# Adaptive-norm transformer block: dilated attention, pooled branch, gated mixing and feed-forward

A Trainium2 kernel in Tile, and a series of changes to it. Each change is traced through the code, then its result is given.

The kernel works on 2048 prompt tokens and 8 sample tokens in two chunks; `mm3` forms each dense product from three TensorE matmuls per 128-row slice over high and low F32R parts. `after_qk` applies the rotary step and the head norm to a query or key piece, splits it into high and low parts in `ohl`, and stores it in the DRAM tiles `qst` and `kst`. `Feed.load` brings one head's query and key columns back as `qt` and `kt`, and `batch` forms scores with two matmuls per unit, adds the mask, exponentiates, transposes and multiplies by value rows. `merger` combines the three dilation groups through their row maxima and sums, and gates, output projection and feed-forward follow. TensorE follows program order under `manual_schedule` with the `Order` generators interleaving its work, and semaphores derived from tile accesses order the other engines and the DMAs.

## The inputs

The reference program's inputs, by name, type and shape:

~~~text
x_prompt: float32 [1, 2048, 1024]
x_sample: float32 [8, 1, 1024]
cache_k_w128: float32 [1, 8, 128, 4, 64]
cache_v_w128: float32 [1, 8, 128, 4, 64]
cache_k_w512: float32 [1, 8, 512, 4, 64]
cache_v_w512: float32 [1, 8, 512, 4, 64]
cache_k_w2048: float32 [1, 8, 2048, 4, 64]
cache_v_w2048: float32 [1, 8, 2048, 4, 64]
state_pool: float32 [1, 8, 15, 512]
c_prompt: float32 [1, 1024]
c_sample: float32 [8, 1024]
norm1_g: float32 [1, 1024]
norm2_g: float32 [1, 1024]
w_ada: float32 [1, 1024, 6144]
b_ada: float32 [1, 6144]
w_in: float32 [1, 1024, 4864]
q_norm_g: float32 [1, 64]
k_norm_g: float32 [1, 64]
w_pool_grp: float32 [1, 4, 128, 128]
pool_scale: float32 [1, 512]
w_pool_br: float32 [1, 512, 1024]
w_attn_br: float32 [1, 256, 1024]
w_out: float32 [1, 1024, 1024]
w_up: float32 [1, 1024, 4096]
w_down: float32 [1, 4096, 1024]
~~~

## The kernel

This version passes the check below. Parts that the changes do not touch are left out, as marked.

~~~python
from contextlib import ExitStack
import numpy as np
import concourse.bass as bass
import concourse.tile as tile
from concourse import mybir
F32 = mybir.dt.float32
F32R = mybir.dt.float32r
AF = mybir.ActivationFunctionType
ALU = mybir.AluOpType
AX = mybir.AxisListType
PSUM = bass.MemoryType.PSUM
DRAM = bass.MemoryType.DRAM
P = 128
D = 1024
KD = 8
SEQ = 2048
NS = 8
T = SEQ + NS
PW = 512
DFF = 4096
EPS = 1e-6
DILS = (1, 4, 16)
KEEP = (128, 512, 2048)
NEG = -1.0e30
DEPTH = 1
HS_AT = 6500
ADA_GAP = 3600
DEPTH_O = 1
R1 = 2
BRS = (
# ... lines 31 to 35 left out
DEPTH_P = 2
GAP_E = 3000
GAP_B = 1500
GAP_W = 3400
LAT_T = 6000.0
LAT_O = 3800.0
VWAIT = 3000.0
LAT_M = 9000.0
PERIOD = 4300.0
PERIOD1 = 4200.0
PERIOD2 = 3600.0
PRIO = 400
CPACK = (("cT", (8, 9)), ("bada", (48,)), ("gn", (2, 8)), ("ident", (128,)), ("ones", (128,)), ("hones", (128,)),
         ("mask", (256,)), ("qkg", (2, 2)), ("psc", (4,)), ("icnt", (4, 16)), ("stT", (4, 8, 15)), ("fold", (9,)),
         ("sel", (16,)), ("par", (2,)))
CPW = sum(int(np.prod(s)) for _, s in CPACK)
HALVES = (
# ... lines 53 to 55 left out
BASE = (0, 1032)
class Order:
    def __init__(self):
        self.now = 0.0
        self.procs = []
        self.busy = False
    def spent(self, ns):
        self.now += ns
    def spawn(self, gen, delay=0.0):
        p = [self.now + delay, gen]
        self.procs.append(p)
        self.poll()
        return p
    def poll(self):
        if self.busy:
            return
        self.busy = True
        again = True
        while again:
            again = False
            for p in list(self.procs):
                if p in self.procs and p[0] <= self.now:
                    again = self.step(p) or again
        self.busy = False
    def step(self, p):
        try:
            w = next(p[1])
            p[0] = self.now + w
            return w == 0
        except StopIteration:
            self.procs.remove(p)
            return False
    def drain(self, p=None):
        while self.procs and (p is None or p in self.procs):
            self.now = max(self.now, min(q[0] for q in self.procs))
            self.poll()
def body(tc, I, O):
    with tc.manual_schedule(engines={mybir.EngineType.PE}):
        emit(tc, I, O)
def emit(tc, I, O):
    nc = tc.nc
    V, S, G, PE, SP = nc.vector, nc.scalar, nc.gpsimd, nc.tensor, nc.sync
    top = ExitStack()
    od = Order()
    def pool(stack, name, bufs=1, space=None, side=None):
        kw = {}
        if space is not None:
            kw["space"] = space
        elif side is not None:
            kw["side"] = side
        if space is not DRAM:
            kw["reuse_waits"] = "tile"
        return stack.enter_context(tc.tile_pool(name=name, bufs=bufs, **kw))
# ... lines 109 to 113 left out
    qst = [dr.tile([P, 4, SEQ], F32, name=f"qst{g}") for g in range(3)]
    kst = [dr.tile([P, 4, SEQ], F32, name=f"kst{g}") for g in range(3)]
    att = [dr.tile([SEQ, 4, 66], F32, name=f"att{g}") for g in range(3)]
    tap = dr.tile([KD, P, T], F32, name="tap")
    taa = dr.tile([KD, P, T], F32, name="taa")
    t1d = dr.tile([KD, P, T], F32, name="t1d")
    ayd = dr.tile([P, 2, 2, T], F32, name="ayd")
    qks = dr.tile([NS, 2, 768], F32, name="qks")
    vscr = dr.tile([T, 768], F32, name="vscr")
    def first():
        return tc.high_priority(offset=PRIO)
    def mm(ps, w, x, start, stop, ns):
        PE.matmul(ps, w, x, start=start, stop=stop)
        od.spent(ns)
    def mm3(ps, ws, xs, poll=True, start=True, stop=True):
        n = len(ws)
        ns = max(107.0, xs[0][0].shape[-1] / 2.4 + 2.5)
        for i in range(n):
            wh, wl = ws[i]
            xh, xl = xs[i]
            mm(ps, wh, xh, start and i == 0, False, ns)
            mm(ps, wh, xl, False, False, ns)
            mm(ps, wl, xh, False, stop and i == n - 1, ns)
            if poll:
                od.poll()
    def small(ps, w, x, ns=220.0):
        mm(ps, w, x, True, True, ns)
    def transpose(ps, x, idn, ns=110.0):
        PE.transpose(ps, x, idn)
        od.spent(ns)
    def wk(wt, nk, off=0):
        return [(wt[:, 0, off + k * P:off + (k + 1) * P], wt[:, 1, off + k * P:off + (k + 1) * P]) for k in range(nk)]
    def load_w(src, eng=G, rp=None, hq=None, n=1024, tag="wh"):
        raw = (rp or rawp).tile([P, 1024], F32, tag="wr", name="wr")
        SP.dma_start(out=raw[:, :n], in_=src)
        wt = (hq or hlp).tile([P, 2, n], F32R, tag=tag, bufs=1 if n < 1024 else None, name="wh")
        with first():
            S.copy(out=wt[:, 0, :n], in_=raw[:, :n])
            eng.tensor_tensor(out=wt[:, 1, :n], in0=raw[:, :n], in1=wt[:, 0, :n].bitcast(F32), op=ALU.subtract)
        return wt
# ... lines 154 to 177 left out
    def weights(*key):
        i = issued[0] - len(ready)
        assert plan[i] == key, (plan[i], key)
        while issued[0] < len(plan) and issued[0] <= i + depth[0]:
            k = plan[issued[0]]
            src = I[k[0]][k[1]] if len(k) == 2 else I[k[0]][k[1], :, k[2] * 1024:(k[2] + 1) * 1024]
            ready.append(load_w(src, G, *(extra if issued[0] == 3 else ())))
            issued[0] += 1
        return ready.pop(0)
    cp = cst.tile([P, CPW], F32, name="cp")
# ... lines 188 to 201 left out
    epsc = cst.tile([P, 1], F32, name="epsc")
    V.memset(epsc, EPS)
    mod = cst.tile([P, 48, 9], F32, name="mod")
    sc = cst.tile([P, 2, KD, 9], F32, name="scg")
    sil = cst.tile([P, KD, 9], F32, name="sil")
    silr = cst.tile([P, KD, 2, 9], F32R, name="silr")
# ... lines 208 to 210 left out
    psc = cst.tile([P, 4], F32, name="psc")
    V.tensor_scalar(out=psc, in0=cv["psc"], scalar1=0.5, scalar2=None, op0=ALU.mult)
    halo = cst.tile([P, 4, 16], F32, name="halo")
# ... lines 214 to 216 left out
    def mod_block(b, row, nr, idn, psp, tag):
        pt = psp.tile([P, 512], F32, tag=tag, name="ps_mt")
        for j in range(4):
            small(pt[:, j * 9:(j + 1) * 9], row[0:nr, j * P:(j + 1) * P], idn)
        V.tensor_tensor(out=mod[:, 4 * b:4 * b + 4, :], in0=pt[:, 0:36].rearrange("p (j r) -> p j r", j=4),
                        in1=bada[:, 4 * b:4 * b + 4].to_broadcast([P, 4, 9]), op=ALU.add)
        for i, lo in ((0, 8), (1, 32)):
            j = 4 * b - lo
            if j in (0, 4):
                V.scalar_tensor_tensor(out=sc[:, i, j:j + 4, :], in0=mod[:, 4 * b:4 * b + 4, :], scalar=1.0,
                                       in1=gn[:, i, j:j + 4].to_broadcast([P, 4, 9]), op0=ALU.add, op1=ALU.mult)
    def ada_block(b, psp, tag, rp, hq, gap, ahead, engs=(V, V)):
        ps = psp.tile([P, 512], F32, tag=tag, name="ps_ada")
        for kk in range(4):
            wt = ahead.pop(0)
            if todo:
                bb, k2 = todo.pop(0)
                ahead.append(load_w(I["w_ada"][bb, k2], engs[k2 % 2], rp, hq))
            for j in range(2):
                k = 2 * kk + j
                lhs = silr[:, k].rearrange("p l r -> p (l r)")
                for hl in range(2):
                    mm(ps[0:18, :], lhs, wt[:, hl, j * 512:(j + 1) * 512], k == 0 and hl == 0, k == KD - 1 and hl == 1, 216.0)
            yield gap
        row = hq.tile([18, 512], F32, tag="arow", bufs=2, name="arow")
        S.copy(out=row, in_=ps[0:18, :])
        yield 2000 if gap else 0
        mod_block(b, row, 18, cv["fold"][0:18, :], stp, "st")
    todo = []
    def rms_sum(np_, acc, x, n, first, eng):
        sq = np_.tile([P, 520], F32, tag="sq", bufs=3, name="sq")
        if first:
            S.activation(out=acc[:, :n], in_=x, func=AF.Square)
        else:
            S.activation(out=sq[:, :n], in_=x, func=AF.Square)
            eng.tensor_tensor(out=acc[:, :n], in0=acc[:, :n], in1=sq[:, :n], op=ALU.add)
    def rms_finish(np_, psp, acc, splits):
        rs = np_.tile([P, 520], F32, tag="rs", bufs=1, name="rs")
        for c0, n in splits:
            ps = psp.tile([P, 512], F32, tag="st", name="ps_st")
            small(ps[:, :n], ones, acc[:, c0:c0 + n], n / 0.6)
            S.activation(out=rs[:, c0:c0 + n], in_=ps[:, :n], func=AF.Sqrt, scale=1.0 / D, bias=epsc)
            V.reciprocal(out=rs[:, c0:c0 + n], in_=rs[:, c0:c0 + n])
        return rs
    def modulated(hf, x, xr, rs, n, i, k, dst, c0, samp, eng):
        sh = (0 if i == 0 else 24) + k
        V.tensor_tensor(out=xr, in0=x, in1=rs[:, :n], op=ALU.mult)
        S.activation(out=hf[:, :n], in_=xr, func=AF.Identity, scale=sc[:, i, k, 0:1], bias=mod[:, sh, 0:1])
        if samp:
            sl = slice(n - NS, n)
            V.tensor_tensor(out=hf[:, sl], in0=xr[:, sl], in1=sc[:, i, k, 1:9], op=ALU.mult)
            V.tensor_tensor(out=hf[:, sl], in0=hf[:, sl], in1=mod[:, sh, 1:9], op=ALU.add)
        S.copy(out=dst[:, k, 0, c0:c0 + n], in_=hf[:, :n])
        eng.tensor_tensor(out=dst[:, k, 1, c0:c0 + n], in0=hf[:, :n], in1=dst[:, k, 0, c0:c0 + n].bitcast(F32), op=ALU.subtract)
    ph1 = ExitStack()
    ps1 = ExitStack()
# ... lines 273 to 276 left out
    npl = pool(nst, "npl", side="left")
    def hx(hb, nk, c0, n):
        return [(hb[:, k, 0, c0:c0 + n], hb[:, k, 1, c0:c0 + n]) for k in range(nk)]
    def load_x(ci, hi, xpool):
        c0, n, _ = HALVES[ci][hi]
        xt = xpool.tile([P, KD, 520], F32, tag="xt", bufs=1, name="xt")
        for k in range(0, KD, 4):
            SP.dma_start(out=xt[:, k:k + 4, :n],
                         in_=I["xT"][k:k + 4, :, BASE[ci] + c0:BASE[ci] + c0 + n].rearrange("k p n -> p k n"))
        return [xt[:, k, :n] for k in range(KD)]
    def x_sum(ci, hi, xs, eng):
        n = HALVES[ci][hi][1]
        acc = npl.tile([P, 520], F32, tag="ssum", bufs=1, name="ssum")
        for k in range(KD):
            rms_sum(npl, acc, xs[k], n, k == 0, eng)
        return acc
    def make_h(ci, hi, xs, rs, hb, ks=range(KD)):
        c0, n, splits = HALVES[ci][hi]
        for k in ks:
            hf = npl.tile([P, 520], F32, tag="sq", bufs=3, name="hf")
            modulated(hf, xs[k], xs[k], rs, n, 0, k, hb, c0, ci == 0 and hi == 1, G if k % 2 else V)
    def subs(ci):
        out = []
        for c0, n, splits in HALVES[ci]:
            for a, m in splits:
                out.append((c0 + a, m))
        return out
    def new_h():
        return hp.tile([P, KD, 2, 1032], F32R, tag="h", name="h")
    def dense(ps, wt, hb, c0, n, nk=KD, off=0):
        mm3(ps[:, :n], wk(wt, nk, off), hx(hb, nk, c0, n))
    def gate(ci, hb, base, m, dst, mmp, factor=None):
        wt = weights("w_in", base + m)
        for c0, n in subs(ci):
            pb = factor() if factor else None
            ps = mmp.tile([P, 512], F32, tag="mm", name="ps_g")
            dense(ps, wt, hb, c0, n)
            th = gtp.tile([P, 512], F32, tag="th", bufs=2, name="th")
            with first():
                S.activation(out=th[:, :n], in_=ps[:, :n], func=AF.Tanh, scale=0.5)
            if pb is not None:
                V.scalar_tensor_tensor(out=th[:, :n], in0=th[:, :n], scalar=1.0, in1=pb[:, :n], op0=ALU.add, op1=ALU.mult)
            (SP if factor else S).dma_start(out=dst[m, :, BASE[ci] + c0:BASE[ci] + c0 + n], in_=th[:, :n])
    def qk_out(qk, i, ab, sq, ps, n):
        with first():
            S.activation(out=ab[:, i, :n], in_=ps[:, :n], func=AF.Copy, scale=qkg[:, qk, i:i + 1])
            S.activation(out=sq[:, i, :n], in_=ps[:, :n], func=AF.Square)
    def qkv(ci, hb, done=None):
# ... lines 325 to 329 left out
        def after_qk(g, qk, t0, n, ab, sq):
            samp = ci == 0 and t0 + n == 1032
            npr = n - NS if samp else n
            cs = ap.tile([P, 2, 512], F32, tag="cs", bufs=2 - ci, name="cs")
            SP.dma_start(out=cs[:, :, :n], in_=I["rope"][:, :, BASE[ci] - 1024 * ci + t0:BASE[ci] - 1024 * ci + t0 + n])
            G.tensor_tensor(out=sq[:, 0, :n], in0=sq[:, 0, :n], in1=sq[:, 1, :n], op=ALU.add)
            a, b, co, si = ab[:, 0, :n], ab[:, 1, :n], cs[:, 0, :n], cs[:, 1, :n]
            t = ap.tile([P, 2, 512], F32, tag="rt", bufs=1, name="rt")
            o = ap.tile([P, 2, 512], F32, tag="ro", bufs=2, name="ro")
# ... lines 339 to 341 left out
            V.tensor_tensor(out=o[:, 1, :n], in0=b, in1=co, op=ALU.mult)
            V.tensor_tensor(out=o[:, 0, :n], in0=o[:, 0, :n], in1=t[:, 0, :n], op=ALU.subtract)
            V.tensor_tensor(out=o[:, 1, :n], in0=o[:, 1, :n], in1=t[:, 1, :n], op=ALU.add)
            yield HS_AT
            pst = stp.tile([P, 512], F32, tag="st", name="ps_hs")
            small(pst[:, :n], hones, sq[:, 0, :n], n / 0.6)
            rs = ap.tile([P, 512], F32, tag="qrs", bufs=2 - ci, name="qrs")
            S.activation(out=rs[:, :n], in_=pst[:, :n], func=AF.Sqrt, scale=1.0 / 64, bias=epsc)
            V.reciprocal(out=rs[:, :n], in_=rs[:, :n])
            for i in range(2):
                V.tensor_tensor(out=o[:, i, :n], in0=o[:, i, :n], in1=rs[:, :n], op=ALU.mult)
            ohl = ap.tile([P, 2048], F32R, tag="ohl", bufs=1, name="ohl")
            dst = (kst if qk else qst)[g]
            for i in range(2):
                oi = o[:, i, :npr]
                oh, ol = (ohl[:, (2 * l + i) * npr:(2 * l + i + 1) * npr] for l in range(2))
                if g == 2:
                    oi = oi.rearrange("p (n q r) -> p q n r", q=2, r=8)
                    oh, ol = (t.rearrange("p (q n r) -> p q n r", q=2, r=8) for t in (oh, ol))
                S.copy(out=oh, in_=oi)
                G.tensor_tensor(out=ol, in0=oi, in1=oh.bitcast(F32), op=ALU.subtract)
            if g == 2:
                SP.dma_start(out=dst.rearrange("p c (q n) -> p (c q) n", q=2)[:, :, t0 // 2:(t0 + npr) // 2],
                             in_=ohl[:, :4 * npr].bitcast(F32).rearrange("p (c n) -> p c n", c=8))
            else:
                SP.dma_start(out=dst[:, :, t0:t0 + npr], in_=ohl[:, :4 * npr].bitcast(F32).rearrange("p (c n) -> p c n", c=4))
            if qk == 1:
                lo = max(t0, SEQ - KEEP[g])
                if lo < t0 + npr:
                    SP.dma_start(out=O[f"k{g}"][:, :, lo - (SEQ - KEEP[g]):t0 + npr - (SEQ - KEEP[g])], in_=o[:, :, lo - t0:npr])
                if samp:
                    SP.dma_start(out=O[f"k{g}"][:, :, KEEP[g]:], in_=o[:, :, npr:n])
            if samp:
                yield 14000
                pt = stp.tile([P, 512], F32, tag="st", name="ps_sq")
                row = ap.tile([NS, 4, 2, 32], F32, tag="row", bufs=2, name="row")
                for i in range(2):
                    transpose(pt[0:NS, i * P:(i + 1) * P], o[:, i, npr:n], ident)
                for i in range(2):
                    V.tensor_copy(out=row[:, :, i, :], in_=pt[0:NS, i * P:(i + 1) * P].rearrange("s (h d) -> s h d", h=4))
                SP.dma_start(out=qks[:, qk, g * 256:(g + 1) * 256], in_=row.rearrange("s h i d -> s (h i d)"))
        for g in (2, 1, 0):
            ws = None
            if ci == 0 and g == 2:
                ws, pss = opened
                for qk in range(2):
                    ab = ap.tile([P, 2, 512], F32, tag="ab", bufs=2, name="ab")
                    sq = ap.tile([P, 2, 512], F32, tag="qsq", bufs=2, name="qsq")
                    for i in range(2):
                        t = 2 * qk + i
                        mm3(pss[t], wk(ws[t], KD)[4:], hx(hb, KD, 0, 512)[4:], True, start=False)
                        qk_out(qk, i, ab, sq, pss[t], 512)
                    last[0] = od.spawn(after_qk(2, qk, 0, 512, ab, sq))
            for qk in range(2):
                wts = ws[2 * qk:2 * qk + 2] if ws else [weights("w_in", 4 + (qk * 3 + g) * 2 + i) for i in range(2)]
                for c0, n in subs(ci)[1 if ws else 0:]:
                    ab = ap.tile([P, 2, 512], F32, tag="ab", bufs=2, name="ab")
                    sq = ap.tile([P, 2, 512], F32, tag="qsq", bufs=2, name="qsq")
                    for i in range(2):
                        ps = mmp.tile([P, 512], F32, tag="mm", name="ps_qk")
                        dense(ps, wts[i], hb, c0, n)
                        qk_out(qk, i, ab, sq, ps, n)
                    last[0] = od.spawn(after_qk(g, qk, ci * 1024 + c0, n, ab, sq))
            wv = [weights("w_v", g, kk) for kk in range(2)]
            tiles = [(j * P, P) for j in range(8)] + ([] if ci else [(1024, NS)])
            for j, (c0, m) in enumerate(tiles):
                ps = mmp.tile([P, 512], F32, tag="mm", name="ps_v")
# ... lines 409 to 416 left out
                if j % nv == 0:
                    vt = ap.tile([P, nv, 256], F32, tag="vt", bufs=2, name="vt")
                with first():
                    V.tensor_copy(out=vt[:m, j % nv, :], in_=ps[:m, :256])
                r0 = ci * 1024 + c0
                gs = slice(g * 256, (g + 1) * 256)
                if m == P and j % nv == nv - 1:
                    v0 = r0 + P - nv * P
                    SP.dma_start(out=vscr[v0:r0 + P, gs].rearrange("(j p) f -> p j f", p=P), in_=vt)
                    lo = max(v0, SEQ - KEEP[g])
                    if lo < r0 + 128:
                        j0 = (lo - v0) // P
                        a = lo - (SEQ - KEEP[g])
                        SP.dma_start(out=O[f"v{g}"][a:a + (nv - j0) * P].rearrange("(j p) f -> p j f", p=P), in_=vt[:, j0:, :])
                elif m == NS:
                    SP.dma_start(out=vscr[SEQ:T, gs], in_=vt[:NS, 0, :])
                    SP.dma_start(out=O[f"v{g}"][KEEP[g]:, :], in_=vt[:NS, 0, :])
# ... lines 434 to 438 left out
    def pool_branch(ci, hb, mid, tail):
        st = ExitStack()
        bp = pool(st, f"pb{ci}", side="right")
        raw = rawp.tile([P, 1024], F32, tag="wr", name="wr")
        SP.dma_start(out=raw[:, :512], in_=I["w_pool_grp"])
        wg = bp.tile([P, 2, 4, P], F32R, tag="wg", bufs=1, name="wg")
        r4 = raw[:, :512].rearrange("p (g e) -> p g e", g=4)
        S.copy(out=wg[:, 0], in_=r4)
        V.tensor_tensor(out=wg[:, 1], in0=r4, in1=wg[:, 0].bitcast(F32), op=ALU.subtract)
        u = bp.tile([P, 4, 16 + 1032], F32, tag="u", bufs=1, name="u")
        V.tensor_copy(out=u[:, :, 0:16], in_=halo)
        pys = [None, None]
        def pooled(hi, gi):
            c0, n, splits = HALVES[ci][hi]
            samp = ci == 0 and hi == 1
            npr = n - NS if samp else n
            if pys[hi] is None:
                pys[hi] = bp.tile([P, 4, 2, 520], F32R, tag="py", bufs=2, name="py")
            py = pys[hi]
            w = 2 << gi
            b0 = 16 + c0
            step = 1
            src_t, src_off = u[:, gi, :], 0
            while step < w:
                need = b0 - (w - 2 * step)
                dst = bp.tile([P, 536], F32, tag="ws", bufs=2, name="ws")
                ln = b0 + npr - need
                (G if hi else V).tensor_tensor(out=dst[:, :ln], in0=src_t[:, need - src_off:need - src_off + ln],
                                in1=src_t[:, need - step - src_off:need - step - src_off + ln], op=ALU.add)
                src_t, src_off = dst, need
                step *= 2
            pf = bp.tile([P, 520], F32, tag="pf", bufs=1, name="pf")
            V.scalar_tensor_tensor(out=pf[:, :npr], in0=src_t[:, :npr], scalar=1.0 / w, in1=u[:, gi, b0:b0 + npr],
                                   op0=ALU.mult, op1=ALU.subtract)
            if ci == 0 and hi == 0:
                V.tensor_tensor(out=src_t[:, 0:16], in0=src_t[:, 0:16], in1=icnt[:, gi, :], op=ALU.mult)
                V.tensor_tensor(out=pf[:, 0:16], in0=src_t[:, 0:16], in1=u[:, gi, b0:b0 + 16], op=ALU.subtract)
            if samp:
                ss = bp.tile([P, NS], F32, tag="ss", bufs=1, name="ss")
                V.tensor_reduce(out=ss, in_=stT[:, gi, :, 16 - w:15], axis=AX.X, op=ALU.add)
                us = u[:, gi, 1040:1048]
                V.tensor_tensor(out=ss, in0=ss, in1=us, op=ALU.add)
                V.scalar_tensor_tensor(out=pf[:, npr:n], in0=ss, scalar=1.0 / w, in1=us, op0=ALU.mult, op1=ALU.subtract)
            ph = bp.tile([P, 2, 520], F32R, tag="ph", bufs=1, name="ph")
            S.copy(out=ph[:, 0, :n], in_=pf[:, :n])
            V.tensor_tensor(out=ph[:, 1, :n], in0=pf[:, :n], in1=ph[:, 0, :n].bitcast(F32), op=ALU.subtract)
            yield 4000
            for a, m in splits:
                ps = stp.tile([P, 512], F32, tag="st", name="ps_pg")
                mm3(ps[:, :m], [(wg[:, 0, gi, :], wg[:, 1, gi, :])], [(ph[:, 0, a:a + m], ph[:, 1, a:a + m])], False)
                S.activation(out=py[:, gi, 0, a:a + m], in_=ps[:, :m], func=AF.Copy, scale=psc[:, gi:gi + 1])
                V.scalar_tensor_tensor(out=py[:, gi, 1, a:a + m], in0=ps[:, :m], scalar=psc[:, gi:gi + 1],
                                       in1=py[:, gi, 0, a:a + m].bitcast(F32), op0=ALU.mult, op1=ALU.subtract)
        def all_pooled(hi):
            for gi in (3, 2, 1, 0):
                yield from pooled(hi, gi)
                yield 1500
        def after(p, gen):
            while p in od.procs:
                yield 300
            yield from gen
        def cols(gis, hi):
            for gi in gis:
                for c0, n in subs(ci):
                    if (c0 >= 512) == (hi == 1):
                        ps = mmp.tile([P, 512], F32, tag="mm", name="ps_u")
                        dense(ps, wts[gi], hb, c0, n)
                        with first():
                            S.copy(out=u[:, gi, 16 + c0:16 + c0 + n], in_=ps[:, :n])
# ... lines 508 to 527 left out
        for hi, t, new in BRS[ci]:
# ... lines 529 to 535 left out
            for m in (2 * t, 2 * t + 1):
                ta = bp.tile([P, 520], F32, tag="ta", bufs=2, name="ta")
                if ci == 0:
                    SP.dma_start(out=ta[:, :n], in_=tap[m, :, t0:t0 + n])
                for a, l in splits:
                    ps = mmp.tile([P, 512], F32, tag="mm", name="ps_pb")
# ... lines 542 to 550 left out
    def sample_attn(sp, pst, tag):
        qkr = sp.tile([32, 2, 3, 64], F32, name="qkr")
        own = sp.tile([32, 3, 64], F32, name="own")
# ... lines 554 to 559 left out
        sall = sp.tile([32, 3, 129], F32, name="sall")
        tmp = sp.tile([32, 3, 64], F32, name="tmp")
# ... lines 562 to 564 left out
        for g in range(3):
            qb = sp.tile([P, NS, 256], F32, tag="big", bufs=3, name="qb")
            SP.dma_start(out=qb, in_=qks[:, 0, g * 256:(g + 1) * 256].partition_broadcast(P))
            kc = sp.tile([P, NS, 256], F32, tag="big", bufs=3, name="kc")
            SP.dma_start(out=kc, in_=I["kc"][g].rearrange("p (s f) -> p s f", s=NS))
            G.tensor_tensor(out=kc, in0=kc, in1=qb, op=ALU.mult)
            sT = sp.tile([P, 32], F32, tag="sT", bufs=3, name="sT")
# ... lines 572 to 574 left out
        for g in range(3):
            ps = pst.tile([P, 512], F32, tag=tag, name="ps_ss")
            transpose(ps[0:32, 0:P], sts[g], ident)
            V.tensor_copy(out=sall[:, g, 0:128], in_=ps[0:32, 0:P])
        mx = sp.tile([32, 4], F32, name="mx")
# ... lines 580 to 584 left out
        acc = sp.tile([P, NS, 4, 64], F32, tag="big", bufs=3, name="acc")
        yield 12000
        for g in range(3):
            ps = pst.tile([P, 512], F32, tag=tag, name="ps_sp")
            transpose(ps[:, 0:32], sall[:, g, 0:128], ident[0:32, 0:32])
            pT = sp.tile([P, NS, 4], F32, tag="pT", bufs=2, name="pT")
            V.tensor_copy(out=pT, in_=ps[:, 0:32].rearrange("p (s h) -> p s h", s=NS))
            vc = sp.tile([P, NS, 4, 64], F32, tag="big", bufs=3, name="vc")
# ... lines 593 to 598 left out
        oo = sp.tile([32, 64], F32, name="oo")
# ... lines 600 to 602 left out
        ox = sp.tile([32, 2, 64], F32, name="ox")
# ... lines 604 to 606 left out
        pa = pst.tile([P, 512], F32, tag=tag, name="ps_sa")
# ... lines 608 to 611 left out
        ys = sp.tile([P, 2, NS], F32, name="ys")
        V.tensor_copy(out=ys, in_=pa[:, 0:16].rearrange("p (i s) -> p i s", i=2))
        pb = pst.tile([P, 512], F32, tag=tag, name="ps_sb")
        small(pb[:, 0:16], ox.rearrange("p i d -> p (i d)"), sel)
        V.tensor_tensor(out=ys, in0=ys, in1=pb[:, 0:16].rearrange("p (i s) -> p i s", i=2), op=ALU.add)
        yh = sp.tile([P, 2, 2, NS], F32R, name="yh")
# ... lines 618 to 621 left out
    def load_x0(op, hi):
        c0, n, _ = HALVES[0][hi]
        xt = op.tile([P, KD, 520], F32, tag="x0", bufs=2, name="x0")
        for k in range(0, KD, 2):
            SP.dma_start(out=xt[:, k:k + 2, :n], in_=I["xT"][k:k + 2, :, c0:c0 + n].rearrange("k p n -> p k n"))
        return [xt[:, k, :n] for k in range(KD)]
    def ada_load(op, b):
        out = []
        for kk in range(4):
            raw = op.tile([P, 1024], F32, tag="wr", bufs=8, name="wr")
            SP.dma_start(out=raw, in_=I["w_ada"][b, kk])
            out += [raw[:, 0:512], raw[:, 512:1024]]
        return out
    def ada_rows(op, b, raws):
        ps = mmp.tile([P, 512], F32, tag="mm", name="ps_ada")
        for k in range(KD):
            mm(ps[0:9, :], sil[:, k, :], raws[k], k == 0, k == KD - 1, 860.0)
        row = op.tile([9, 512], F32, tag="arow", bufs=1, name="arow")
        with first():
            S.copy(out=row, in_=ps[0:9, :])
        return lambda: mod_block(b, row, 9, ident[0:9, 0:9], stp, "st")
    def opening():
# ... lines 644 to 654 left out
        def part(t):
            if t:
                ws.append(weights(*keys[t]))
            pss.append(mmp.tile([P, 512], F32, tag="mm", name="ps_qk"))
            mm3(pss[t], wk(ws[t], KD)[:4], hxs[:4], False, stop=False)
# ... lines 660 to 694 left out
    for _ in range(2):
        b, kk = todo.pop(0)
        ahead2.append(load_w(I["w_ada"][b, kk], V, rwp, rwh))
    def more_ada():
        for b in range(4, 12):
            yield from ada_block(b, mmp, "mm", rwp, rwh, ADA_GAP, ahead2)
# ... lines 701 to 727 left out
    def mid0():
        gate(0, h0, 24, KD - 2, taa, mmp)
        gate(0, h0, 24, KD - 1, taa, mmp)
    def tail0():
        free[0] = True
    pool_branch(0, h0, mid0, tail0)
    od.drain(nh)
    nst.close()
    pool_branch(1, h1[0], lambda: gate(1, h1[0], 24, 0, taa, mmp), lambda: None)
    ps1.close()
    psa = ExitStack()
# ... lines 739 to 750 left out
    class Feed:
        def __init__(self):
            self.specs = []
            for qis in ((0, 1), None, (2, 3)):
                if qis is None:
                    self.specs += [(2, 2, h, rh) for rh in range(2) for h in range(4)]
                else:
                    self.specs += [(1 if qis[0] == 0 else 3, g, h, qi) for qi in qis for g in (1, 0) for h in range(4)]
            self.ready = []
            self.used = 0
            self.turn = 0
        def fill(self):
            while self.used + len(self.ready) < len(self.specs):
                st_, g, h, part = self.specs[self.used + len(self.ready)]
                if st_ > stage[0] or len(self.ready) >= (3 if atb[0] else 2):
                    break
                if atb[0] is not None:
                    at = (atb[0], ata, ata)[self.turn % 3]
                    self.turn += 1
                else:
                    at = ata
                self.ready.append(self.load(at, g, h, part))
        def load(self, at, g, h, part):
            sl = at.tile([P, 3072], F32R, tag="slab", bufs=2 if at is ata else 1, name="slab")
            hs = slice(h * 32, (h + 1) * 32)
            if g == 2:
                q0, q1 = 1024 * part, 1024 * part + 1024
                k0, k1 = q0, q1
            else:
                q0, q1 = 512 * part, 512 * part + 512
                k0, k1 = max(q0 - (512 if g else 128), 0), q1
            nq, nk = q1 - q0, k1 - k0
            qt, kt = sl[:, 0:nq], sl[:, nq:nq + 2 * nk].rearrange("p (l n) -> p l n", l=2)
            SP.dma_start(out=qt.bitcast(F32), in_=qst[g][hs, :, q0:q1].rearrange("p c n -> c p n"))
            for i in range(2):
                SP.dma_start(out=kt[i * 64:(i + 1) * 64].bitcast(F32),
                             in_=kst[g][hs, :, k0:k1].rearrange("p (l i) n -> i p l n", l=2))
            return qt, kt
        def take(self):
            self.fill()
            s = self.ready.pop(0)
            self.used += 1
            return s
    feed = Feed()
    def batch(units, slabs, vaps, ost, u0, done):
        qt, kt = slabs
        ps = scp.tile([P, 512], F32, tag="sc", name="ps_s")
        off = 0
        for qa, ka, nk, _ in units:
            ns = max(107.0, nk / 2.4 + 2.5)
            for hl in range(2):
                mm(ps[:, off:off + nk], qa(qt), ka(kt[:, hl, :]), hl == 0, hl == 1, ns)
            off += nk
        pe = pp.tile([P, 512], F32, tag="pe", bufs=3, name="pe")
        off = 0
        for i, (_, _, nk, mo) in enumerate(units):
            o = ost[:, u0 + i, :]
            V.tensor_tensor_reduce(out=pe[:, off:off + nk], in0=ps[:, off:off + nk], in1=mask[:, mo:mo + nk],
                                   scale=-0.125, scalar=3.0e38, op0=ALU.add, op1=ALU.min, accum_out=o[:, 64:65])
            S.activation(out=pe[:, off:off + nk], in_=pe[:, off:off + nk], func=AF.Exp, scale=-1.0,
                         bias=o[:, 64:65], accum_out=o[:, 65:66])
            off += nk
        yield LAT_T
        pt = trp.tile([P, 512], F32, tag="tr", name="ps_t")
        for j in range(off // P):
            transpose(pt[:, j * P:(j + 1) * P], pe[:, j * P:(j + 1) * P], ident)
        px = pp.tile([P, 512], F32, tag="px", bufs=2, name="px")
        S.copy(out=px[:, :off], in_=pt[:, :off])
        yield LAT_O
        po = ovp.tile([P, 512], F32, tag="ov", name="ps_o")
        j = 0
        for i, (_, _, nk, _) in enumerate(units):
            nb = nk // P
            for b in range(nb):
                mm(po[:, i * 64:(i + 1) * 64], px[:, j * P:(j + 1) * P], vaps[i][b], b == 0, b == nb - 1, 214.0)
# ... lines 826 to 830 left out
    def vtile(at):
        return at.tile([P, 2048], F32, tag="vt", bufs=1, name="vt")
    def otile():
        return ata.tile([P, 4, 66], F32, tag="ost", bufs=6, name="ost")
    def vat(i):
        return atb[0] if atb[0] is not None and i % 2 else ata
    def wide_jobs():
        for rh in range(2):
# ... lines 839 to 842 left out
            for h in range(4):
                slabs = feed.take()
                for r0 in (0, 4):
                    ost = otile()
                    def done(h=h, ost=ost, r0=r0, rh=rh):
                        SP.dma_start(out=att[2][:, h, :].rearrange("(n q r) f -> q n r f", q=4, r=4)[2 * rh + r0 // 4], in_=ost)
                    un, va = [], []
                    for r in range(r0, r0 + 4):
                        f = lambda t, r=r: t[:, bass.ds(r, P, step=8)]
                        un.append((f, f, P, 128))
                        va.append([vt[:, r, h * 64:(h + 1) * 64]])
                    yield (un, slabs, va, ost, 0, done)
                    feed.fill()
    def local_jobs(qi):
        q0 = 512 * qi
        if atb[0] is None:
            yield None
        vt = vtile(vat(0)).rearrange("p (b r f) -> p b r f", b=2, r=4)
        for b in range(2):
            base = q0 - 512 + 512 * b
            if base >= 0:
                SP.dma_start(out=vt[:, b], in_=vscr[base:base + 512, 256:512].rearrange("(n r) f -> n r f", r=4))
        yield VWAIT
        for h in range(4):
            slabs = feed.take()
            hs = slice(h * 64, (h + 1) * 64)
            ost = otile()
            def done1(h=h, ost=ost):
                SP.dma_start(out=att[1][q0:q0 + 512, h, :].rearrange("(n r) f -> n r f", r=4), in_=ost)
            step = 4 if qi == 0 else 2
            for r0 in range(0, 4, step):
                un, va = [], []
                for r in range(r0, r0 + step):
                    fq = lambda t, r=r: t[:, bass.ds(r, P, step=4)]
                    nk = P if qi == 0 else 256
                    fk = lambda t, r=r, nk=nk: t[:, bass.ds(r, nk, step=4)]
                    un.append((fq, fk, nk, 256 - nk))
                    va.append([vt[:, b, r, hs] for b in range(2 - nk // P, 2)])
                yield (un, slabs, va, ost, r0, done1 if r0 + step == 4 else None)
                feed.fill()
        if vat(1) is ata:
            yield None
        vt0 = vtile(vat(1))[:, 0:1280].rearrange("p (b f) -> p b f", b=5)
        b0 = 1 if qi == 0 else 0
        SP.dma_start(out=vt0[:, b0:], in_=vscr[q0 - 128 + b0 * 128:q0 + 512, 0:256].rearrange("(b p) f -> p b f", p=P))
        if vat(1) is ata:
            yield VWAIT
        for h in range(4):
            slabs = feed.take()
            hs = slice(h * 64, (h + 1) * 64)
            ost = otile()
            def done0(h=h, ost=ost):
                SP.dma_start(out=att[0][q0:q0 + 512, h, :].rearrange("(j p) f -> p j f", p=P), in_=ost)
            k0 = max(q0 - 128, 0)
            for j0 in range(0, 4, 2):
                un, va = [], []
                for j in (j0, j0 + 1):
                    lone = qi == 0 and j == 0
                    nk = P if lone else 256
                    s0 = q0 + 128 * j + 128 - nk - k0
                    fq = lambda t, j=j: t[:, j * P:(j + 1) * P]
                    fk = lambda t, s0=s0, nk=nk: t[:, s0:s0 + nk]
                    un.append((fq, fk, nk, 256 - nk))
                    va.append([vt0[:, b, hs] for b in ([j + 1] if lone else [j, j + 1])])
                yield (un, slabs, va, ost, j0, done0 if j0 == 2 else None)
                feed.fill()
    def merger():
        ogs = []
        def load_og(i):
            og = mgo.tile([P, 3, 4, 66], F32, tag="og", bufs=2, name="og")
            for g in range(3):
                SP.dma_start(out=og[:, g], in_=att[g][P * i:P * i + P])
            ogs.append(og)
        for i in range(16):
            while i // 4 not in merges:
# ... lines 918 to 922 left out
            og = ogs.pop(0)
            if i < 15 and (i + 1) // 4 in merges:
                load_og(i + 1)
            nm = og[:, :, :, 64]
            mn = mgo.tile([P, 4], F32, tag="mn", bufs=1, name="mn")
            V.tensor_tensor(out=mn, in0=nm[:, 0], in1=nm[:, 1], op=ALU.min)
            V.tensor_tensor(out=mn, in0=mn, in1=nm[:, 2], op=ALU.min)
            w = mgo.tile([P, 3, 4], F32, tag="w", bufs=1, name="w")
            for g in range(3):
                V.tensor_tensor(out=w[:, g], in0=mn, in1=nm[:, g], op=ALU.subtract)
            S.activation(out=w, in_=w, func=AF.Exp)
            dn = mgo.tile([P, 3, 4], F32, tag="dn", bufs=1, name="dn")
# ... lines 935 to 940 left out
            y = mgo.tile([P, 3, 4, 64], F32, tag="y", bufs=1, name="y")
# ... lines 942 to 945 left out
            ps = stp.tile([P, 512], F32, tag="st", name="ps_y")
# ... lines 947 to 949 left out
            yt = mgo.tile([P, 2, 2, P], F32R, tag="yt", bufs=2, name="yt")
            S.copy(out=yt[:, :, 0], in_=pv)
            V.tensor_tensor(out=yt[:, :, 1], in0=pv, in1=yt[:, :, 0].bitcast(F32), op=ALU.subtract)
            c = r0 + (8 if i > 7 else 0)
            SP.dma_start(out=ayd[:, :, :, c:c + P], in_=yt.bitcast(F32))
# ... lines 955 to 968 left out
    def attention():
# ... lines 970 to 981 left out
        for qi in (2, 3):
            yield from run_jobs(local_jobs(qi), PERIOD)
            if qi == 2:
                merges.append(2)
        merges.append(3)
    def group_done(g):
        if g == 2:
            stage[0] = 2
# ... lines 990 to 999 left out
    def wtile(name):
        return p3["tp"].tile([P, 520], F32, tag="w", bufs=9, name=name)
    def branches(ci, hi, hb, gap):
        c0, n, splits = HALVES[ci][hi]
        t0 = BASE[ci] + c0
        ay = p3["tp"].tile([P, 2, 2, 520], F32R, tag="ay", bufs=1, name="ay")
        SP.dma_start(out=ay[:, :, :, :n].bitcast(F32), in_=ayd[:, :, :, t0:t0 + n])
        def gates_of(m):
            ta, t1 = wtile("ta3"), wtile("t13")
            SP.dma_start(out=ta[:, :n], in_=taa[m, :, t0:t0 + n])
            SP.dma_start(out=t1[:, :n], in_=t1d[m, :, t0:t0 + n])
            return ta, t1
        ahead = [gates_of(0), gates_of(1)]
        yield 4000
        for m in range(KD):
# ... lines 1015 to 1021 left out
            for a, l in splits:
                ps = mmp.tile([P, 512], F32, tag="mm", name="ps_ab")
# ... lines 1024 to 1029 left out
    def early():
        while ap_ in od.procs:
            yield 300
        ats.close()
        p3["ha"] = pool(ph3, "ha", side="right")
        p3["tp"] = pool(ph3, "tp", side="right")
        hbs = [p3["ha"].tile([P, KD, 2, 520], F32R, tag="h", name="ha2"), None]
        p3["hbs"] = hbs
        yield from branches(0, 0, hbs[0], GAP_E)
    er = od.spawn(early())
    pbs = []
    def load_pb(m, c0, n):
        pb = mgo.tile([P, 512], F32, tag="pb", bufs=2, name="pb")
        SP.dma_start(out=pb[:, :n], in_=tap[m, :, BASE[1] + c0:BASE[1] + c0 + n])
        return pb
    def factors():
        order = [(m, c0, n) for m in range(KD) for c0, n in subs(1)]
        nxt = load_pb(*order[0])
        for i in range(len(order)):
            pb = nxt
            nxt = load_pb(*order[i + 1]) if i + 1 < len(order) else None
            yield pb
# ... lines 1052 to 1069 left out
    def new_half(hi):
        return (hbp if hi else p3["ha"]).tile([P, KD, 2, 520], F32R, tag="h", name="hb2" if hi else "ha2")
    def last_cols(ci, hi, n, a, l):
        return ci == 0 and hi == 1 and a + l == n
    def norm2(ci, hi, acc, hb, xa):
        c0, n, splits = HALVES[ci][hi]
        yield 2500
        rs = rms_finish(tp, stp, acc, splits)
        for k in range(KD):
            hg, hf = wtile("hg"), wtile("hf")
            modulated(hf, xa[k][:, c0:c0 + n], hg[:, :n], rs, n, 1, k, hb, 0, ci == 0 and hi == 1, G if k % 2 else V)
    def project(ci, hi, hb, xa, load_xa=None):
        c0, n, splits = HALVES[ci][hi]
        acc = tp.tile([P, 520], F32, tag="ssum", bufs=1, name="ssum3")
        for m in range(KD):
# ... lines 1085 to 1087 left out
            for a, l in splits:
                ps = mmp.tile([P, 512], F32, tag="mm", name="ps_wo")
# ... lines 1090 to 1092 left out
                with first():
                    V.scalar_tensor_tensor(out=xa[m][:, c0 + a:c0 + a + lp], in0=ps[:, :lp], scalar=mod[:, 16 + m, 0:1],
                                           in1=xa[m][:, c0 + a:c0 + a + lp], op0=ALU.mult, op1=ALU.add)
                    if last:
                        t8 = tp.tile([P, NS], F32, tag="t8", bufs=2, name="t8")
# ... lines 1098 to 1106 left out
    def up(ci, f, hi, wt, hb):
        c0, n, splits = HALVES[ci][hi]
        rt = fp.tile([P, 2, 520], F32R, tag="rt", bufs=6, name="rt")
        for a, l in splits:
            ps = mmp.tile([P, 512], F32, tag="mm", name="ps_up")
            dense(ps, wt, hb, a, l)
            r1 = fp.tile([P, 512], F32, tag="r1", bufs=R1, name="r1")
# ... lines 1114 to 1119 left out
    def down(ci, fb, hi, wts, rts, xa, accs):
        c0, n, splits = HALVES[ci][hi]
        for m in range(KD):
            x = xa[m]
            for a, l in splits:
                ps = mmp.tile([P, 512], F32, tag="mm", name="ps_dn")
# ... lines 1126 to 1144 left out
    for ci in range(2):
# ... lines 1146 to 1150 left out
        def load_xa():
            k = len(xa)
            if k < KD:
                x = xp.tile([P, 1032], F32, tag=f"xa{k}", name=f"xa{k}")
                SP.dma_start(out=x[:, :width], in_=I["xT"][k, :, BASE[ci]:BASE[ci] + width])
                xa.append(x)
        load_xa()
        accs = tp.tile([P, KD, NS], F32, tag="accs", bufs=1, name="accs") if ci == 0 else None
# ... lines 1159 to 1191 left out
def tables():
# ... lines 1193 to 1196 left out
    rope = np.stack([np.tile(np.cos(ang), (4, 1)), np.tile(np.sin(ang), (4, 1))], 1).astype(f32)
# ... lines 1198 to 1213 left out
def mtiles(w):
    k, m = w.shape
    return w.reshape(k // P, P, m // P, P).transpose(2, 1, 0, 3).reshape(m // P, P, k)
def lay_out(a):
# ... lines 1218 to 1226 left out
    d["qkg"] = np.stack([np.tile(a[n][0].reshape(2, 1, 32), (1, 4, 1)).reshape(2, P).T for n in ("q_norm_g", "k_norm_g")], 1)
# ... lines 1228 to 1256 left out
OUTS = {"yT": (KD, P, T), "up": (P, 4, 15), "us": (P, 4, NS), "st14": (NS, 14, PW)}
# ... lines 1258 to 1277 left out
def kernel(**inputs):
    import concourse.bacc as bacc
    from concourse.bass_utils import run_bass_kernel_spmd
    arrays = lay_out(inputs)
    nc = bacc.Bacc("TRN2", target_bir_lowering=False, num_devices=1)
    I = {k: nc.dram_tensor("in_" + k, v.shape, mybir.dt.from_np(v.dtype), kind="ExternalInput").ap() for k, v in arrays.items()}
    O = {k: nc.dram_tensor("out_" + k, s, F32, kind="ExternalOutput").ap() for k, s in OUTS.items()}
    with tile.TileContext(nc) as tc:
        body(tc, I, O)
    r = run_bass_kernel_spmd(nc, [{"in_" + k: v for k, v in arrays.items()}], core_ids=[0])
    return returned({k: r.results[0]["out_" + k] for k in OUTS})
~~~

## The check

Each version is built for the chip and then run in the instruction-level simulator with its race detector on. The run must end, and the outputs must be finite and agree with the reference within bounds. A version can fail by a data race (a PSUM bank conflict among them), a semaphore race, a deadlock, NaN or inf, wrong values, a read of memory that it has not written, or a refusal by the build. The simulator fills memory that was never written with NaN and refuses most reads of bytes that still belong to an earlier tile. Tile gives a tile its slot at its first write; tiles of one tag take their slots in the order in which the code first writes them, while other ready work may be reordered; a deadlock over slots is found when the kernel is built.

## Change 1, to the kernel above

~~~diff
--- before.py
+++ after.py
@@ -354,7 +354,7 @@
             dst = (kst if qk else qst)[g]
             for i in range(2):
                 oi = o[:, i, :npr]
-                oh, ol = (ohl[:, (2 * l + i) * npr:(2 * l + i + 1) * npr] for l in range(2))
+                oh, ol = (ohl[:, (2 * i + l) * npr:(2 * i + l + 1) * npr] for l in range(2))
                 if g == 2:
                     oi = oi.rearrange("p (n q r) -> p q n r", q=2, r=8)
                     oh, ol = (t.rearrange("p (q n r) -> p q n r", q=2, r=8) for t in (oh, ol))
@@ -781,10 +781,12 @@
                 k0, k1 = max(q0 - (512 if g else 128), 0), q1
             nq, nk = q1 - q0, k1 - k0
             qt, kt = sl[:, 0:nq], sl[:, nq:nq + 2 * nk].rearrange("p (l n) -> p l n", l=2)
-            SP.dma_start(out=qt.bitcast(F32), in_=qst[g][hs, :, q0:q1].rearrange("p c n -> c p n"))
             for i in range(2):
-                SP.dma_start(out=kt[i * 64:(i + 1) * 64].bitcast(F32),
-                             in_=kst[g][hs, :, k0:k1].rearrange("p (l i) n -> i p l n", l=2))
+                rows = slice(i * 64, (i + 1) * 64)
+                SP.dma_start(out=qt[rows].bitcast(F32),
+                             in_=qst[g][hs, :, q0:q1].rearrange("p (i l) n -> p i l n", l=2)[:, :, i, :].rearrange("p i n -> (p i) n"))
+                SP.dma_start(out=kt[rows].bitcast(F32),
+                             in_=kst[g][hs, :, k0:k1].rearrange("p (i l) n -> (p i) l n", l=2))
             return qt, kt
         def take(self):
             self.fill()
~~~

The change reorders the blocks of `ohl` by rotary half first, and makes `Feed.load` fill `qt` and `kt` with two matching 64-row loads each. Two things are to be checked: whether each row of `qt` holds the same head dimension and rotary half as that row of `kt`, and whether the `(p i)` views of `qst` and `kst` select the high and low parts intended.

The blocks stored at c = 0 to 3 are high half 0, low half 0, high half 1 and low half 1. In `"p (i l) n -> p i l n"` with `l=2`, c splits into rotary half c // 2 and part c % 2. The index `[:, :, i, :]` uses the loop variable as the part, and `"p i n -> (p i) n"` puts dimension p and half i at row 2p + i. So `qt` rows 0-63 hold the high queries and rows 64-127 the low queries. `"p (i l) n -> (p i) l n"` places the keys at the same row 2p + i in both 64-row loads. Every row of `qt` and `kt` carries the same dimension and half.

Within one head p steps by 4 * `SEQ` elements and i by 2 * `SEQ`, so `(p i)` is one even step over 64 rows. In `kt` the part stays on the free axis: `kt[:, 0, :]` is high and `kt[:, 1, :]` low. `hl` = 0 in `batch` sums qh·kh and ql·kh, and `hl` = 1 adds qh·kl and ql·kl. All four combinations occur once for both halves. `Feed.load` fills all 128 rows of both views.

Verdict: it passes the check.

Result: the version passed the check.

## Change 2, on top of change 1

~~~diff
--- before.py
+++ after.py
@@ -355,12 +355,28 @@
             for i in range(2):
                 oi = o[:, i, :npr]
                 oh, ol = (ohl[:, (2 * i + l) * npr:(2 * i + l + 1) * npr] for l in range(2))
-                if g == 2:
-                    oi = oi.rearrange("p (n q r) -> p q n r", q=2, r=8)
-                    oh, ol = (t.rearrange("p (q n r) -> p q n r", q=2, r=8) for t in (oh, ol))
-                S.copy(out=oh, in_=oi)
-                G.tensor_tensor(out=ol, in0=oi, in1=oh.bitcast(F32), op=ALU.subtract)
-            if g == 2:
+                parts = [(oi, oh, ol)]
+                if g == 1:
+                    m = 64 if qk else npr // 4
+                    parts = [tuple(t.rearrange(s, r=4, n=m) for t, s in (
+                        (oi, "p (c n r) -> p c r n"), (oh, "p (c r n) -> p c r n"), (ol, "p (c r n) -> p c r n")))]
+                elif g == 2 and qk == 0:
+                    parts = [tuple(t.rearrange(s, q=2, r=8) for t, s in (
+                        (oi, "p (n q r) -> p q n r"), (oh, "p (q n r) -> p q n r"), (ol, "p (q n r) -> p q n r")))]
+                elif g == 2:
+                    parts = [(oi[:, c * 256:(c + 1) * 256].rearrange("p (n q r) -> p q r n", q=2, r=8),
+                              *(t.rearrange("p (q c r n) -> p c q r n", q=2, r=8, n=16)[:, c] for t in (oh, ol)))
+                             for c in range(npr // 256)]
+                for pi, ph, pl in parts:
+                    S.copy(out=ph, in_=pi)
+                    G.tensor_tensor(out=pl, in0=pi, in1=ph.bitcast(F32), op=ALU.subtract)
+            if g == 1 and qk == 0 and npr < 512:
+                t1, j1 = t0 // 512 * 512, t0 % 512 // 4
+                d4 = dst[:, :, t1:t1 + 512].rearrange("p c (r n) -> p c r n", r=4)
+                for c in range(4):
+                    SP.dma_start(out=d4[:, c, :, j1:j1 + npr // 4],
+                                 in_=ohl[:, c * npr:(c + 1) * npr].bitcast(F32).rearrange("p (r n) -> p r n", r=4))
+            elif g == 2:
                 SP.dma_start(out=dst.rearrange("p c (q n) -> p (c q) n", q=2)[:, :, t0 // 2:(t0 + npr) // 2],
                              in_=ohl[:, :4 * npr].bitcast(F32).rearrange("p (c n) -> p c n", c=8))
             else:
~~~

The change makes `after_qk` store the group 1 queries and keys and the group 2 keys with each residue's tokens contiguous inside blocks. Two things are to be checked: whether the strided `bass.ds` selections in `wide_jobs` and `local_jobs` pick the intended tokens from the stored order, and whether the group 1 query pieces shorter than 512 land in their places in `qst`.

Group 1 keys are stored with `m = 64`: inside each 256-token block, column 64r + n holds token 4n + r. `local_jobs` still selects `t[:, bass.ds(r, nk, step=4)]`. For r = 0 its columns 0, 4 and 64 are tokens 0, 16 and 1. The value rows `vt[:, b, r, hs]` come from `"(n r) f -> n r f"`, so row 1 is token 4 and row 16 is token 64. The weight computed from key token 16 multiplies the value of token 4.

Group 2 keys are stored as `(q c r n)` with n = 16, so in section 0 the columns 0, 8 and 16 are tokens 0, 128 and 1. `wide_jobs` applies one `f` with step 8 to both views. In `qt`, still ordered `q n r`, those columns are tokens 0, 16 and 32. Queries meet keys of other residues.

A short group 1 query piece is written at `t1` + 128r + `j1` + n, and `j1` is `t0 % 512 // 4`. That is residue r's slot for token `t0` + 4n + r, so short pieces land properly. The selections in both job generators break the scores.

Verdict: it gives wrong values.

Result: the version gave wrong values.

~~~text
output 0 (1, 2048, 1024): relative error 5.542e-01 (under 2e-2 is asked for); farthest at (0, 1268, 234): 62.82395935058594 for 188.76589965820312
output 1 (8, 1, 1024): relative error 1.139e-05 (under 2e-2 is asked for); farthest at (1, 0, 867): -27.91460609436035 for -27.9112548828125
output 2 (1, 1, 128, 4, 64): relative error 6.589e-07 (under 2e-2 is asked for); farthest at (0, 0, 16, 2, 17): 7.484411716461182 for 7.484451770782471
output 3 (1, 1, 128, 4, 64): relative error 2.395e-06 (under 2e-2 is asked for); farthest at (0, 0, 66, 3, 3): -11.82629108428955 for -11.826355934143066
output 4 (1, 1, 512, 4, 64): relative error 6.121e-07 (under 2e-2 is asked for); farthest at (0, 0, 473, 1, 47): 7.933804035186768 for 7.933840751647949
[cut]
~~~

## Change 3, on top of change 1

This one passes the check and is taken as given; later changes start from it.

~~~diff
--- before.py
+++ after.py
@@ -355,12 +355,28 @@
             for i in range(2):
                 oi = o[:, i, :npr]
                 oh, ol = (ohl[:, (2 * i + l) * npr:(2 * i + l + 1) * npr] for l in range(2))
-                if g == 2:
-                    oi = oi.rearrange("p (n q r) -> p q n r", q=2, r=8)
-                    oh, ol = (t.rearrange("p (q n r) -> p q n r", q=2, r=8) for t in (oh, ol))
-                S.copy(out=oh, in_=oi)
-                G.tensor_tensor(out=ol, in0=oi, in1=oh.bitcast(F32), op=ALU.subtract)
-            if g == 2:
+                parts = [(oi, oh, ol)]
+                if g == 1:
+                    m = 64 if qk else npr // 4
+                    parts = [tuple(t.rearrange(s, r=4, n=m) for t, s in (
+                        (oi, "p (c n r) -> p c r n"), (oh, "p (c r n) -> p c r n"), (ol, "p (c r n) -> p c r n")))]
+                elif g == 2 and qk == 0:
+                    parts = [tuple(t.rearrange(s, q=2, r=8) for t, s in (
+                        (oi, "p (n q r) -> p q n r"), (oh, "p (q n r) -> p q n r"), (ol, "p (q n r) -> p q n r")))]
+                elif g == 2:
+                    parts = [(oi[:, c * 256:(c + 1) * 256].rearrange("p (n q r) -> p q r n", q=2, r=8),
+                              *(t.rearrange("p (q c r n) -> p c q r n", q=2, r=8, n=16)[:, c] for t in (oh, ol)))
+                             for c in range(npr // 256)]
+                for pi, ph, pl in parts:
+                    S.copy(out=ph, in_=pi)
+                    G.tensor_tensor(out=pl, in0=pi, in1=ph.bitcast(F32), op=ALU.subtract)
+            if g == 1 and qk == 0 and npr < 512:
+                t1, j1 = t0 // 512 * 512, t0 % 512 // 4
+                d4 = dst[:, :, t1:t1 + 512].rearrange("p c (r n) -> p c r n", r=4)
+                for c in range(4):
+                    SP.dma_start(out=d4[:, c, :, j1:j1 + npr // 4],
+                                 in_=ohl[:, c * npr:(c + 1) * npr].bitcast(F32).rearrange("p (r n) -> p r n", r=4))
+            elif g == 2:
                 SP.dma_start(out=dst.rearrange("p c (q n) -> p (c q) n", q=2)[:, :, t0 // 2:(t0 + npr) // 2],
                              in_=ohl[:, :4 * npr].bitcast(F32).rearrange("p (c n) -> p c n", c=8))
             else:
@@ -850,8 +866,9 @@
                         SP.dma_start(out=att[2][:, h, :].rearrange("(n q r) f -> q n r f", q=4, r=4)[2 * rh + r0 // 4], in_=ost)
                     un, va = [], []
                     for r in range(r0, r0 + 4):
-                        f = lambda t, r=r: t[:, bass.ds(r, P, step=8)]
-                        un.append((f, f, P, 128))
+                        fq = lambda t, r=r: t[:, bass.ds(r, P, step=8)]
+                        fk = lambda t, r=r: t.rearrange("p (c r n) -> p c r n", r=8, n=16)[:, :, r]
+                        un.append((fq, fk, P, 128))
                         va.append([vt[:, r, h * 64:(h + 1) * 64]])
                     yield (un, slabs, va, ost, 0, done)
                     feed.fill()
@@ -875,9 +892,9 @@
             for r0 in range(0, 4, step):
                 un, va = [], []
                 for r in range(r0, r0 + step):
-                    fq = lambda t, r=r: t[:, bass.ds(r, P, step=4)]
+                    fq = lambda t, r=r: t[:, r * P:(r + 1) * P]
                     nk = P if qi == 0 else 256
-                    fk = lambda t, r=r, nk=nk: t[:, bass.ds(r, nk, step=4)]
+                    fk = lambda t, r=r: t.rearrange("p (c r n) -> p c r n", r=4, n=64)[:, :, r]
                     un.append((fq, fk, nk, 256 - nk))
                     va.append([vt[:, b, r, hs] for b in range(2 - nk // P, 2)])
                 yield (un, slabs, va, ost, r0, done1 if r0 + step == 4 else None)
~~~

## Change 4, on top of change 3

~~~diff
--- before.py
+++ after.py
@@ -892,9 +892,9 @@
             for r0 in range(0, 4, step):
                 un, va = [], []
                 for r in range(r0, r0 + step):
-                    fq = lambda t, r=r: t[:, r * P:(r + 1) * P]
+                    fq = lambda t, r=r: t[:, bass.ds(r, P, step=4)]
                     nk = P if qi == 0 else 256
-                    fk = lambda t, r=r: t.rearrange("p (c r n) -> p c r n", r=4, n=64)[:, :, r]
+                    fk = lambda t, r=r, nk=nk: t[:, bass.ds(r, nk, step=4)]
                     un.append((fq, fk, nk, 256 - nk))
                     va.append([vt[:, b, r, hs] for b in range(2 - nk // P, 2)])
                 yield (un, slabs, va, ost, r0, done1 if r0 + step == 4 else None)
~~~

The change makes the group 1 selections `fq` and `fk` in `local_jobs` take every fourth column again, leaving the stores in `after_qk` alone. Two things are to be checked: whether a step of 4 over `qt` and `kt` selects the tokens of residue `r` in the order stored, and whether the selected keys line up with the value rows in `vt`.

A 512-token group 1 query piece is stored with m = `npr // 4` = 128: column 128r + n holds token 4n + r. A shorter piece goes through `d4` to the same layout. `fq` now takes `bass.ds(r, P, step=4)`. For r = 0 its row 1 is column 4, which is token 16, and its row 32 is column 128, which is token 1 of residue 1. `done1` writes `ost` through `"(n r) f -> n r f"`, so row 1 is delivered as token 4 and row 32 as token 128. The result computed for one token is filed under another.

The keys lie in 256-token blocks with m = 64, column 64r + n holding token 4n + r. `fk` with step 4 and r = 0 reads column 4, token 16, as key 1, and column 64, token 1, as key 16. `vt[:, b, r, hs]` holds value token 4 in row 1 and value token 64 in row 16. Weights from one key multiply another key's value, and `mask` is applied by position to tokens in this mixed order. Group 1's part of nearly every merged prompt row is wrong.

Verdict: it gives wrong values.

Result: the version gave wrong values.

~~~text
output 0 (1, 2048, 1024): relative error 4.745e-01 (under 2e-2 is asked for); farthest at (0, 744, 547): -42.542823791503906 for 92.46862030029297
output 1 (8, 1, 1024): relative error 1.139e-05 (under 2e-2 is asked for); farthest at (1, 0, 867): -27.91460609436035 for -27.9112548828125
output 2 (1, 1, 128, 4, 64): relative error 6.589e-07 (under 2e-2 is asked for); farthest at (0, 0, 16, 2, 17): 7.484411716461182 for 7.484451770782471
output 3 (1, 1, 128, 4, 64): relative error 2.395e-06 (under 2e-2 is asked for); farthest at (0, 0, 66, 3, 3): -11.82629108428955 for -11.826355934143066
output 4 (1, 1, 512, 4, 64): relative error 6.121e-07 (under 2e-2 is asked for); farthest at (0, 0, 473, 1, 47): 7.933804035186768 for 7.933840751647949
[cut]
~~~

## Change 5, on top of change 3

~~~diff
--- before.py
+++ after.py
@@ -361,7 +361,7 @@
                     parts = [tuple(t.rearrange(s, r=4, n=m) for t, s in (
                         (oi, "p (c n r) -> p c r n"), (oh, "p (c r n) -> p c r n"), (ol, "p (c r n) -> p c r n")))]
                 elif g == 2 and qk == 0:
-                    parts = [tuple(t.rearrange(s, q=2, r=8) for t, s in (
+                    parts = [tuple(t.rearrange(s, q=4, r=4) for t, s in (
                         (oi, "p (n q r) -> p q n r"), (oh, "p (q n r) -> p q n r"), (ol, "p (q n r) -> p q n r")))]
                 elif g == 2:
                     parts = [(oi[:, c * 256:(c + 1) * 256].rearrange("p (n q r) -> p q r n", q=2, r=8),
@@ -377,8 +377,9 @@
                     SP.dma_start(out=d4[:, c, :, j1:j1 + npr // 4],
                                  in_=ohl[:, c * npr:(c + 1) * npr].bitcast(F32).rearrange("p (r n) -> p r n", r=4))
             elif g == 2:
-                SP.dma_start(out=dst.rearrange("p c (q n) -> p (c q) n", q=2)[:, :, t0 // 2:(t0 + npr) // 2],
-                             in_=ohl[:, :4 * npr].bitcast(F32).rearrange("p (c n) -> p c n", c=8))
+                nq = 2 if qk else 4
+                SP.dma_start(out=dst.rearrange("p c (q n) -> p (c q) n", q=nq)[:, :, t0 // nq:(t0 + npr) // nq],
+                             in_=ohl[:, :4 * npr].bitcast(F32).rearrange("p (c n) -> p c n", c=4 * nq))
             else:
                 SP.dma_start(out=dst[:, :, t0:t0 + npr], in_=ohl[:, :4 * npr].bitcast(F32).rearrange("p (c n) -> p c n", c=4))
             if qk == 1:
@@ -866,7 +867,7 @@
                         SP.dma_start(out=att[2][:, h, :].rearrange("(n q r) f -> q n r f", q=4, r=4)[2 * rh + r0 // 4], in_=ost)
                     un, va = [], []
                     for r in range(r0, r0 + 4):
-                        fq = lambda t, r=r: t[:, bass.ds(r, P, step=8)]
+                        fq = lambda t, r=r: t[:, bass.ds(r // 4 * 512 + r % 4, P, step=4)]
                         fk = lambda t, r=r: t.rearrange("p (c r n) -> p c r n", r=8, n=16)[:, :, r]
                         un.append((fq, fk, P, 128))
                         va.append([vt[:, r, h * 64:(h + 1) * 64]])
~~~

The change stores the group 2 queries in four residue sections instead of two, and adapts the `qst` store and the query selection in `wide_jobs`. Two things are to be checked: whether `fq` picks from `qt` the same residue that `fk` picks from `kt` for each `r`, and whether the sections written at `t0 // nq` fill `qst` and `kst` without gaps or overlaps.

The query rearrange with `q=4, r=4` reads token 16n + 4q + r of a piece and stores section q at column 4n + r. In `qst` the sections are 2048 / 4 = 512 columns wide, and `Feed.load` gives part `rh` the columns 1024·rh to 1024·rh + 1023, which are sections 2·rh and 2·rh + 1. `fq` starts at `r // 4 * 512 + r % 4` with step 4, so row j is token 16j + 4(2·rh + r // 4) + r % 4 = 16j + 8·rh + r. Its last column is 512 + 3 + 4·127 = 1023, inside `qt`. `fk` takes key j = 16c + n of section `rh`, which is token 256c + 16n + 8·rh + r, again 16j + 8·rh + r. `done` files row j under that same token.

Both the earlier split of 2·8 and the new one of 4·4 divide a piece by 16, so the pieces still divide evenly. A piece fills `npr // 4` columns from `t0 // 4` in each of 16 (c q) rows, matching the 16 blocks of `ohl`. Adjoining pieces meet exactly. Keys keep `nq` = 2, eight blocks and their former places.

Verdict: it passes the check.

Result: the version passed the check.
